# A change to a kernel

A Trainium2 kernel in raw Bass. Each change is traced through the code before it is run; then its result is given, and at the end why.

## The inputs

From the reference program:

~~~python
D_MODEL = 1024
BATCH = 1
SEQ = 1024
DEPTH = 2
DEC_BATCH = 8
DEC_SEQ = 1
PAST_LEN = 2048
PAGE_SIZE = 128
N_EVEN = (DEPTH + 1) // 2
N_ODD = DEPTH // 2
C_CONV = D_MODEL // 2
CONV_W = 3
H_FOX = 8
HD_FOX = (D_MODEL // 2) // H_FOX
D_FOX = H_FOX * HD_FOX
H_GLA = 4
DK_GLA = (D_MODEL // 2) // H_GLA
DV_GLA = D_MODEL // H_GLA
GATE_RANK = 16
GLA_TAU = 16.0
GLA_CHUNK = 64
D_FF = 4 * D_MODEL
Q_BLOCK = 128
EPS = 1e-6
kernel_name = "hybrid_conv_fox_gla_decoder_step"
~~~

The reference program's inputs, by name, type and shape:

~~~text
x_prompt: float32 [1, 1024, 1024]
x_sample: float32 [8, 1, 1024]
c_prompt: float32 [1, 1024]
c_sample: float32 [8, 1024]
cache_k: float32 [160, 1, 128, 8, 64]
cache_v: float32 [160, 1, 128, 8, 64]
cache_logf: float32 [160, 1, 128, 8]
page_table: int32 [8, 16]
state_conv: float32 [8, 1, 2, 512]
state_gla: float32 [8, 1, 4, 128, 256]
g_mix: float32 [2, 1024]
g_ffn: float32 [2, 1024]
w_ada: float32 [2, 1024, 6144]
b_ada: float32 [2, 6144]
w_in_even: float32 [1, 1024, 3080]
b_f: float32 [1, 8]
g_q: float32 [1, 64]
g_k: float32 [1, 64]
w_conv: float32 [1, 3, 512]
w_out_even: float32 [1, 1024, 1024]
w_in_odd: float32 [1, 1024, 3088]
w_gk: float32 [1, 16, 512]
b_gk: float32 [1, 512]
g_o: float32 [1, 256]
w_out_odd: float32 [1, 1024, 1024]
w_ff1: float32 [2, 1024, 4096]
w_ff2: float32 [2, 4096, 1024]
~~~

## The kernel

This version passes the check below. Parts that the changes do not touch are left out, as marked.

~~~python
from contextlib import ExitStack
import concourse.bass as bass
from concourse import mybir
F32 = mybir.dt.float32
F32R = mybir.dt.float32r
BF16 = mybir.dt.bfloat16
I32 = mybir.dt.int32
U32 = mybir.dt.uint32
ALU = mybir.AluOpType
ACT = mybir.ActivationFunctionType
X = mybir.AxisListType.X
ds = bass.ds
P = 128
D = 1024
KT = D // P
SEQ = 1024
NB = SEQ // P
NS = 8
T = NS + SEQ
CH = T // 3
NC = NS + 1
# ... lines 22 to 24 left out
NG, DK, DV = 4, 128, 256
CHUNK = 64
TAU = 16.0
# ... lines 28 to 30 left out
class V:
    def __init__(self, c, g=0, L=0):
        self.c, self.g, self.L = c, g, L
        self.v = c + g * L if L else c
    def plus(self, n):
        return V(self.c + n, self.g, self.L)
    def times(self, m):
        return V(self.c * m, self.g, self.L * m)
    @property
    def half(self):
        assert self.L % 2 == 0
        return V(self.c // 2, self.g, self.L // 2)
    @property
    def par(self):
        assert self.L % 2 == 0
        return self.c % 2
class Link:
    def __init__(self, eng, sem):
        self.eng, self.sem, self.n = eng, sem, V(0)
# ... lines 50 to 53 left out
def loop(eng, n, per, body, link=None, links=0, peel=0):
    for j in range(peel):
        body(V(j))
    n -= peel
    inner, body = body, lambda i: inner(i.plus(peel))
    full = n // per
    start = link.n if link else None
    if full > 1:
        with eng.Fori(0, full) as g:
            if link:
                link.n = V(start.c, g, per * links)
            for j in range(per):
                body(V(j, g, per))
            if link:
                assert link.n.c == start.c + per * links, (link.n.c - start.c, per)
        if link:
            link.n = V(start.c + full * per * links)
        done = full * per
    else:
        done = 0
    for j in range(done, n):
        body(V(j))
def build(nc, x_prompt, x_sample, c_prompt, c_sample, cache_k, cache_v, cache_logf, page_table, state_conv,
# ... lines 77 to 80 left out
    with ExitStack() as ctx:
        slab_start = (nc.sbuf_base + 31) // 32 * 32
        def at(name, shape, dt, offset):
            return nc.alloc_sbuf_tensor_at(name, shape, dt, offset=offset)
# ... lines 85 to 89 left out
        TILE = T * 4
        A0 = slab_start
        B0 = A0 + KT * TILE
        C0 = B0 + KT * TILE
# ... lines 94 to 96 left out
        def put(name, shape, dt=F32):
            o = top[0]
            top[0] += size(shape, dt)
            return at(name, shape, dt, o)
# ... lines 101 to 104 left out
        tmp = put("tmp", [P, 2, T])
        ident = put("ident", [P, P])
        ones = put("ones", [P, P])
        pairmask = put("pairmask", [P, P])
        eye8 = put("eye8", [P, 8, 8])
# ... lines 110 to 148 left out
        gob = put("gob", [P, DV])
        wgk = put("wgk", [P, NG * DK])
        bcum = put("bcum", [P, T])
        qe = put("qe", [P, T])
        ke = put("ke", [P, T])
        scanm = put("scanm", [P, SEQ])
        S = tmp[:, 0, 3 * DV:4 * DV]
        kdn = put("kdn", [P, 2, 2, P])
# ... lines 157 to 166 stand in the diff
        xT = at("xT", [P, KT, T], F32, A0)
        hh = at("hh", [P, KT, T], F32R, B0)
        hl = at("hl", [P, KT, T], F32R, C0)
        hid = [at(n, [P, 2, 2, T], F32R, F0 + i * 4 * TILE) for i, n in enumerate(("hid_hi", "hid_lo"))]
        ada = at("ada", [P, 4, KT, 512], F32, B0)
        xin = at("xin", [P, NB, D], F32, F0)
        vec1 = at("vec1", [P, P], F32, W0)
        vec2 = at("vec2", [16, P], F32, W0 + 512)
        c9 = at("c9", [NC, D], F32, W0 + 1024)
        c9e = at("c9e", [NC, D], F32, W0 + 1024 + 4096)
        xs = at("xs", [NS, D], F32, W0 + 1024 + 8192)
        sconv = at("sconv", [16, 512], F32, W0 + 1024 + 12288)
        scT = at("scT", [P, KT, NC], F32, W0 + 1024 + 12288 + 2048)
        modrow = at("modrow", [NC, 2, 512], F32, W0 + 16384)
# ... lines 181 to 186 stand in the diff
        ya = at("ya", [P, 4, T], F32, F0 + 16384)
        sq8 = at("sq8", [NS, 2, 512], F32, C0)
        crow = at("crow", [10, 512], F32, C0 + 8192)
        sqs = at("sqs", [P, 2, NB, NH * HD], F32, B0)
        qT = at("qT", [HD + 2, SEQ], F32, B0)
        kT = at("kT", [HD + 2, SEQ], F32, B0 + 4096)
        PT = at("PT", [P, NB * (NB + 1) // 2 * P], F32, B0 + 8192)
        rden = at("rden", [P, SEQ], F32, B0 + 26624)
        qbc = at("qbc", [P, 512], F32, B0 + 30720)
        mx8 = at("mx8", [P, 8], F32, B0 + 32768)
        small = at("small", [P, 32], F32, B0 + 32768 + 32)
# ... lines 198 to 200 left out
        LT = at("LT", [P, NH, P], F32, B0)
        TB = at("TB", [P, NH, P], F32, B0 + 4096)
        LN = at("LN", [8, NH, P], F32, B0 + 8192)
        ptot = at("ptot", [P, NH], F32, B0 + 12288)
# ... lines 205 to 216 stand in the diff
        def acc(par):
            return ps[:, 3 * par:3 * par + 3, 0:CH]
        def thirds(ap):
            return ap.rearrange("p (c n) -> p c n", c=3)
        def sem(name):
            return ctx.enter_context(nc.semaphore(name))
# ... lines 223 to 228 left out
        acc_done = sem("acc_done")
        acc_free = [sem("acc_free0"), sem("acc_free1")]
        passed = sem("passed")
# ... lines 232 to 243 left out
        sq_ready = sem("sq_ready")
# ... lines 245 to 251 left out
        x_spilled = sem("x_spilled")
# ... lines 253 to 304 left out
        gb_rs = sem("gb_rs")
        gb_out = sem("gb_out")
        g_stored = sem("g_stored")
# ... lines 308 to 324 stand in the diff
        wie = w_in_even[0].rearrange("(k p) n -> p k n", p=P)
        woe = w_out_even[0].rearrange("(k p) n -> p k n", p=P)
        wio = w_in_odd[0].rearrange("(k p) n -> p k n", p=P)
        woo = w_out_odd[0].rearrange("(k p) n -> p k n", p=P)
        E_IN, O_IN = w_in_even.shape[2], w_in_odd.shape[2]
        U_IN, U_OUT, U_MLP = [0, 97], [25, 122], [33, 130]
        T_NORM, T_IN, T_OUT, T_MLP = [0, 34, 195, 229], [1, 196], [26, 221], [35, 230]
# ... lines 332 to 339 left out
        def all_read(eng, t):
            eng.wait_ge(acc_free[0], (t + 1) // 2)
            eng.wait_ge(acc_free[1], t // 2)
        def done(t, nn):
            return t.plus(1 - nn).v
        @block.sync
        def _(sp):
# ... lines 347 to 372 left out
            def load_unit(u, src):
                if u.c >= 2 or u.L:
                    sp.wait_ge(w_split, u.plus(-1).v)
                sp.sem_inc(passed, 1)
                dst = stage[:, u.c % 2, :]
                if len(src.shape) == 3:
                    dst = dst.rearrange("p (k n) -> p k n", n=P)
                sp.dma_start(dst, src).then_inc(w_loaded[u.par], 16)
            def in_units(base, w, col, n, per=4):
                loop(sp, n, per, lambda i: load_unit(i.plus(base), w[:, :, ds(i.times(P).plus(col).v, P)]), peel=2)
            def mlp_units(l):
                base = U_MLP[l]
# ... lines 385 to 424 left out
            def load_pages(b):
                if b.c or b.L:
                    sp.wait_ge(k_used, b.times(8).v)
                sp.sem_inc(passed, 1)
                sp.dma_start(qbc[:, :], qstore[ds(b.v, 1), :].to_broadcast([P, 512])).then_inc(qbc_in, 16)
                for j in range(16):
# ... lines 431 to 435 left out
                    sp.sem_inc(passed, 1)
# ... lines 437 to 443 left out
            sp.wait_ge(x_spilled, 16)
            sp.wait_ge(y_ready, KT)
            sp.dma_start(xT[:, :, :], xstore.rearrange("p (k n) -> p k n", k=KT)).then_inc(x_back, 16)
            for i in (6, 7):
                load_unit(V(U_OUT[0] + i), woe[:, :, i * P:(i + 1) * P])
            mlp_units(0)
            sp.wait_ge(gate_cleared, 1)
            sp.dma_start(gob[:, :], g_o.to_broadcast([P, DV])).then_inc(gate_loaded, 16)
            sp.dma_start(wgk[P - 16:P, :], w_gk[0]).then_inc(gate_loaded, 16)
# ... lines 453 to 472 stand in the diff
                sp.dma_start(y_prompt[0, b * P:(b + 1) * P, :], ynat[:, b, :]).then_inc(outs, 16)
            sp.wait_ge(y_kept, NB + 1)
            sp.dma_start(y_sample.rearrange("b s d -> (b s) d"), ysn[:, :]).then_inc(outs, 16)
            sp.wait_ge(outs, 16 * (NB + 1))
            sp.wait_ge(gla_stored, 16 * NG)
# ... lines 478 to 495 left out
        def _(pool):
# ... lines 497 to 523 left out
            def split(u, used=None):
                if used is None and u.c >= 4:
                    used = V(used_at[u.c - 4])
                if used is not None:
                    pool.wait_ge(acc_done, used.v)
                pool.wait_ge(w_loaded[u.par], u.half.times(16).plus(16).v)
                pool.sem_inc(passed, 1)
# ... lines 531 to 536 left out
            for l in range(DEPTH):
# ... lines 538 to 543 left out
                if l == 0:
                    pool.wait_ge(prep_dve, 6)
                    def head(h):
# ... lines 547 to 550 left out
                        pool.sem_inc(passed, 1)
                        link(pool.tensor_copy(Psum[:, :], PT[:, 0:SEQ]))
                        for j in range(1, NB):
                            pool.wait_ge(a_p, n.plus(2 + sum(1 for q in key_pieces if 1 <= q[0] <= j)).v)
                            o = Psum[:, j * P:SEQ]
                            add = pool.tensor_tensor(o, o, PT[:, key_at[j]:key_at[j] + SEQ - j * P], ALU.add)
# ... lines 557 to 572 left out
                base, done = U_MLP[l], T_MLP[l] - 2 * l - 2
# ... lines 574 to 582 left out
        def _(pe):
            def turn(out, in_):
                k = in_.shape[0]
                return pe.transpose(out, in_, ident[0:k, 0:k])
# ... lines 587 to 598 left out
            def gemm(u, t):
                pe.wait_ge(w_split, u.plus(1).v)
                s = u.c % 4
                product(t, [(whi[:, s, k * P:(k + 1) * P], wlo[:, s, k * P:(k + 1) * P], hh[:, k, :], hl[:, k, :])
                            for k in range(KT)])
# ... lines 604 to 766 left out
            def head(h, odd):
                n = h.times(NP)
                first = not (h.c or h.L)
# ... lines 770 to 773 left out
                pe.sem_inc(passed, 1)
# ... lines 775 to 777 left out
                if not first:
                    pe.wait_ge(a_p, n.v)
                    pe.sem_inc(passed, 1)
# ... lines 781 to 785 left out
                for p, (i, c, lo, w) in enumerate(query_pieces):
                    if p >= 2:
                        pe.wait_ge(a_max, n.plus(p - 1).v)
                    pe.sem_inc(passed, 1)
# ... lines 790 to 800 left out
                pe.sem_inc(passed, 1)
# ... lines 802 to 807 left out
                def scores(p):
# ... lines 809 to 811 left out
                    pe.sem_inc(passed, 1)
# ... lines 813 to 819 left out
                pe.wait_ge(vp_ready, h.half.plus(1).v if h.L else h.c // 2 + 1)
                if not odd and not first:
                    pe.wait_ge(a_pair, h.half.v)
                for p, (j, c, lo, w) in enumerate(key_pieces):
# ... lines 824 to 826 left out
                    pe.sem_inc(passed, 1)
# ... lines 828 to 833 left out
                pe.sem_inc(passed, 1)
# ... lines 835 to 850 left out
            gemm_pair(V(U_IN[1]), V(T_IN[1]), h_ready, 2)
            loop(pe, 6, 4, lambda i: gemm(i.plus(U_IN[1] + 2), i.plus(T_IN[1] + 2)), peel=2)
            gemm(V(U_IN[1] + 8), V(T_IN[1] + 8))
            def values(i):
# ... lines 855 to 860 stand in the diff
                    last = pe.matmul(ps[:, c, 0:CH], wgh[:, :], tmp[:, 1, c * CH:(c + 1) * CH], start=True, stop=True)
                last.then_inc(g_pe, 1)
                pe.wait_ge(g_dve, h.times(6).plus(6).v)
                n = h.times(NB)
                first = not (h.c or h.L)
                def scores(b):
                    cols = slice(NS + b * P, NS + (b + 1) * P)
                    pe.matmul(ps[:, 0, 0:P], ke[:, cols], qe[:, cols], start=True, stop=True).then_inc(gb_a, 1)
                    turn(ps[:, 1, 0:P], bcum[:, cols]).then_inc(gb_a, 1)
                def turned(b):
                    m = n.plus(b)
                    pe.wait_ge(gb_out, m.plus(1).v)
                    if b or not first:
                        pe.wait_ge(g_trk, m.v)
                    pe.sem_inc(passed, 1)
                    for e in range(2):
                        last = turn(ps[:, 6, e * P:(e + 1) * P],
                                    tmp[:, 0, DV * (b % 2) + e * P:DV * (b % 2) + (e + 1) * P])
                    last.then_inc(g_tr, 1)
                scores(0)
                for b in range(NB):
                    m = n.plus(b)
                    pe.wait_ge(gb_scores, m.plus(1).v)
                    pe.wait_ge(gb_kd, m.plus(1).v)
# ... lines 885 to 890 stand in the diff
                    O = ps[:, 2 + b % 2, 0:DV]
                    pe.matmul(O, aT[:, b % 2, :], v, start=True, stop=False, skip_group_check=True)
                    state = h.times(2 * NB + 1).plus(2 * b + 1)
                    pe.matmul(ps[:, 4, 0:DV], kdn[:, b % 2, 0, :], v, start=True, stop=True).then_inc(gb_kv, 1)
                    pe.wait_ge(gb_state, state.v)
                    pe.matmul(ps[:, 5, 0:DV], kdn[:, b % 2, 1, :], v, start=True, stop=True).then_inc(gb_kv, 1)
                    for c in range(2):
                        half = slice(CHUNK * c, CHUNK * (c + 1))
                        if c:
                            if b:
                                turned(b - 1)
# ... lines 902 to 933 stand in the diff
            all_read(pe, T_MLP[1] + 160)
            for b in range(NB + 1):
                if b >= 2:
                    pe.wait_ge(y_kept, b - 1)
                for k in range(KT):
                    if b < NB:
                        last = turn(ps[:, 2 * (b % 2) + k // 4, (k % 4) * P:(k % 4 + 1) * P],
# ... lines 941 to 945 left out
        def _(act):
            link = Link(act, act_link)
            def rsqrt(out, in_, n, sem, read=None, read_count=None):
                if read is None:
                    link(act.activation(out, in_, ACT.Ln, bias=eps[0:out.shape[0], 0:1], scale=1.0 / n))
                else:
                    act.activation(out, in_, ACT.Ln, bias=eps[0:out.shape[0], 0:1], scale=1.0 / n).then_inc(read, 1)
                    act.wait_ge(read, read_count)
                act.activation(out, out, ACT.Exp, scale=-0.5).then_inc(sem, 1)
            def norm(n, last_tiles=None):
                l, w = n // 2, n % 2
                for k in range(KT):
                    if last_tiles is not None:
                        t = V(last_tiles + k)
                        act.wait_ge(acc_free[t.par], t.half.plus(1).v)
                    if k >= 3:
                        act.wait_ge(sq_added, (KT - 1) * n + k - 2)
                    act.activation(tmp[:, k % 2, :] if k else sqsum[:, :], xT[:, k, :], ACT.Square).then_inc(sq_ready, 1)
# ... lines 964 to 966 left out
                for k in range(KT):
                    act.wait_ge(norm_scaled, KT * n + k + 1)
                    link(act.activation(tmp[:, k % 2, NS:T], tmp[:, k % 2, NS:T], ACT.Identity,
                                        bias=modT[:, l, 24 * w + k, NS:NC], scale=gain[:, n, k, NS:NC]))
                    act.wait_ge(norm_affine, KT * n + k + 1)
                    act.activation(hh[:, k, :], tmp[:, k % 2, :], ACT.Copy).then_inc(norm_hi, 1)
            def token_tile(i, t, nn, keep):
                act.wait_ge(acc_done, done(t, nn))
                if i.c >= 2 or i.L:
                    act.wait_ge(nat_done, i.plus(-1).v)
                act.activation(thirds(tmp[:, i.c % 2, :]), acc(t.par), ACT.Copy).then_inc(tmp_full, 1)
                act.activation(keep, ps[:, 3 * t.par, 0:NS], ACT.Copy).then_inc(acc_free[t.par], 1)
            def mlp(l):
                t0, nn = T_MLP[l], 2 * l + 2
                def up(i, t):
                    for j in range(2):
                        q = i.times(2).plus(2 * NPAIR * l + j)
                        act.wait_ge(acc_done, done(t.plus(j), nn))
# ... lines 985 to 987 left out
                        act.activation(thirds(tmp[:, j, :]), acc(tt.par), ACT.Relu).then_inc(acc_free[tt.par], 1)
                        act.wait_ge(hid_squared, q.plus(1).v)
                        act.activation(hid[0][:, i.c % 2, j, :], tmp[:, j, :], ACT.Copy).then_inc(hid_hi_ready, 1)
# ... lines 991 to 993 left out
            act.activation(c9e[:, :], c9[:, :], ACT.Exp, scale=-1.0).then_inc(silu_pos, 1)
            for k in range(KT):
                act.wait_ge(xt_done, k + 1)
                act.activation(xT[:, k, NS:T].rearrange("p (a n) -> p a n", a=2),
                               ps[:, 2 + 2 * (k % 2):4 + 2 * (k % 2), :], ACT.Copy).then_inc(xt_kept, 1)
            act.wait_ge(xt_kept, KT)
            def modulation(i):
# ... lines 1001 to 1003 left out
                act.activation(modrow[:, i.c % 2, :], ps[0:NC, 6 + i.c % 2, :], ACT.Copy).then_inc(mod_rows, 1)
# ... lines 1005 to 1007 left out
            def residual_out(l):
                act.wait_ge(h_ready, KT * (2 * l + 1))
                act.dma_start(xstore.rearrange("p (k n) -> p k n", k=KT), xT[:, :, :]).then_inc(x_spilled, 16)
            residual_out(0)
            loop(act, 12, 2, lambda i: token_tile(i, i.plus(T_IN[0]), 1, sF[:, ds(i.v, 1), :].rearrange("p a n -> p (a n)")), peel=2)
            def conv(c):
                t = c.times(3).plus(T_IN[0] + 12)
                act.wait_ge(acc_done, done(t, 1))
                if c.c < 2 and not c.L:
                    act.wait_ge(nat_done, 12)
                else:
                    u = c.times(3).plus(T_IN[0] + 12 - 6 + 1)
                    act.wait_ge(acc_free[u.par], u.half.plus(1).v)
                act.activation(thirds(tmp[:, c.c % 2, :]), acc(t.par), ACT.Copy).then_inc(acc_free[t.par], 1)
# ... lines 1022 to 1032 left out
            act.activation(lft[:, :, :], lft[:, :, :], ACT.Ln, bias=1.0).then_inc(prep_act, 1)
            act.wait_ge(prep_dve, 4)
            rsqrt(rsq[:, :], rsq[:, :], HD, prep_act)
            def sequence(b):
                act.wait_ge(d_dve, b.times(6).plus(2 + 3).v)
                act.activation(PBx[:, :, :], PBx[:, :, :], ACT.Exp).then_inc(d_act, 1)
            def head(h, odd):
                n = h.times(NP)
                first = not (h.c or h.L)
# ... lines 1042 to 1045 left out
                act.activation(qT[:, :].rearrange("p (a n) -> p a n", a=2), ps[0:HD + 2, 4:6, :], ACT.Copy).then_inc(a_q, 1)
# ... lines 1047 to 1052 left out
                for p, (j, c, lo, w) in enumerate(key_pieces):
                    act.wait_ge(a_st, n.plus(p + 1).v)
                    o = key_at[j] + lo - j * P
                    act.activation(PT[:, o:o + w], ps[:, 4 + p % 2, 0:w], ACT.Exp).then_inc(a_p, 1)
                act.wait_ge(a_den, h.plus(1).v)
                if not odd and not first:
                    act.wait_ge(a_pair, h.half.v)
                act.activation(rden[rows, :].rearrange("p (a n) -> p a n", a=2), ps[rows, 0:2, :], ACT.Ln).then_inc(a_lnd, 1)
            def pair(p):
# ... lines 1062 to 1064 left out
                act.activation(rden[:, :], rden[:, :], ACT.Exp, scale=-1.0).then_inc(a_rden, 1)
# ... lines 1066 to 1069 left out
            for k in range(4):
                act.activation(hh[:, k, :], ya[:, k, :], ACT.Copy).then_inc(y_hi, 1)
            act.activation(hh[:, 4:8, 0:NS], ysam[:, :, :], ACT.Copy).then_inc(y_hi, 1)
            for c in range(4):
                act.activation(hh[:, 4 + c, NS:T].rearrange("p (b n) -> p b n", n=P), QK[:, 0, :, c * P:(c + 1) * P],
                               ACT.Copy).then_inc(y_hi, 1)
# ... lines 1076 to 1079 left out
            def query_or_key(i, k):
                t = i.plus(T_IN[1] + 4 * k)
                act.wait_ge(acc_done, done(t, 3))
                if not k and not i.c and not i.L:
                    act.wait_ge(x_spilled, 32)
                act.activation(qk1[:, ds(i.times(2).plus(k).v, 1), :].rearrange("p o (c n) -> p (o c) n", c=3),
                               acc(t.par), ACT.Copy).then_inc(acc_free[t.par], 1)
            for k in range(2):
                loop(act, 4, 2, lambda i: query_or_key(i, k), peel=2 if k == 0 else 0)
            loop(act, 8, 2, lambda i: token_tile(i.plus(13), i.plus(T_IN[1] + 8), 3,
                                                 vs_f[:, ds(i.v, 1), :].rearrange("p a n -> p (a n)")))
            t = V(T_IN[1] + 16)
# ... lines 1092 to 1097 stand in the diff
                link(act.activation(tmp[:, 0, :], tmp[:, 0, :], ACT.Exp))
                act.activation(tmp[:, 0, :], tmp[:, 0, :], ACT.Ln, bias=1.0).then_inc(g_act, 1)
# ... lines 1100 to 1105 stand in the diff
                act.wait_ge(g_dve, g.plus(5).v)
                act.activation(tmp[:, 0, NS:T], tmp[:, 0, NS:T], ACT.Exp, scale=1.0 / TAU).then_inc(g_act, 1)
                first = not (h.c or h.L)
                def keys(b):
                    m = h.times(NB).plus(b)
                    act.wait_ge(gb_a, m.times(2).plus(2).v)
                    if b >= 2 or not first:
# ... lines 1113 to 1155 stand in the diff
            norm(3, T_OUT[1])
            mlp(1)
            act.wait_ge(g_stored, 16 * NG)
        @block.vector
        def _(dve):
            link = Link(dve, dve_link)
            tt, stt = dve.tensor_tensor, dve.scalar_tensor_tensor
            def add_square(n, k):
                dve.wait_ge(sq_ready, KT * n + k + 1)
                tt(sqsum[:, :], sqsum[:, :], tmp[:, k % 2, :], ALU.add).then_inc(sq_added, 1)
                dve.wait_ge(sq_added, (KT - 1) * n + k)
            def norm(n):
# ... lines 1168 to 1171 left out
                def low(k):
                    dve.wait_ge(norm_hi, KT * n + k + 1)
                    tt(hl[:, k, :], tmp[:, k % 2, :], hh[:, k, :].bitcast(F32), ALU.subtract).then_inc(h_ready, 1)
                for k in range(KT):
                    if k >= 2:
                        dve.wait_ge(h_ready, KT * n + k - 1)
                    tt(tmp[:, k % 2, :], xT[:, k, :], rstd[:, :], ALU.mult).then_inc(norm_scaled, 1)
# ... lines 1179 to 1188 left out
            def residual(t, nn, f, l, comp):
                dve.wait_ge(acc_done, done(t, nn))
# ... lines 1191 to 1197 left out
                stt(out=x2, in0=ps[:, s + 1:s + 3, 0:CH], scalar=modT[:, l, m, NS:NC], in1=x2,
                    op0=ALU.mult, op1=ALU.add).then_inc(acc_free[t.par], 1)
                dve.wait_ge(acc_free[t.par], t.half.plus(1).v)
# ... lines 1201 to 1206 left out
            def mlp(l):
                t0, nn = T_MLP[l], 2 * l + 2
                def up(i, t):
                    for j in range(2):
                        q = i.times(2).plus(2 * NPAIR * l + j)
                        tj = t.plus(j)
                        dve.wait_ge(acc_free[tj.par], tj.half.plus(1).v)
                        tt(tmp[:, j, :], tmp[:, j, :], tmp[:, j, :], ALU.mult).then_inc(hid_squared, 1)
# ... lines 1215 to 1241 left out
            def modulation(i):
                dve.wait_ge(mod_turned, i.plus(1).v)
                n = i.times(4).v
                tt(modA[:, ds(n, 4), :], ps[:, 4 + i.c % 2, 0:4 * NC].rearrange("p (f c) -> p f c", f=4),
                   vecT[:, ds(n, 4)].unsqueeze(2).to_broadcast([P, 4, NC]), ALU.add).then_inc(ada_kept, 1)
# ... lines 1247 to 1340 left out
            def sequence_scores(b):
# ... lines 1342 to 1352 left out
                dve.tensor_reduce(mx8[:, :], sc[:, :, :].rearrange("p g h -> p h g"), X, ALU.max).then_inc(d_dve, 1)
                dve.wait_ge(d_pe, b.times(4).plus(2 + 1).v)
                link(dve.tensor_reduce(small[0:8, 0:1], ps[0:8, 7, 0:P], X, ALU.max))
                dve.tensor_scalar(small[0:8, 8:16], ident[0:8, 0:8], small[0:8, 0:1], None, ALU.mult).then_inc(d_dve, 1)
# ... lines 1357 to 1360 left out
            def sequence_sums(b):
                dve.wait_ge(d_act, b.plus(1).v)
                dve.tensor_reduce(small[:, 16:24], PBx[:, :, :].rearrange("p g h -> p h g"), X, ALU.add).then_inc(d_dve, 1)
# ... lines 1364 to 1373 left out
            def head(h):
                n = h.times(NP)
                first = not (h.c or h.L)
# ... lines 1377 to 1384 left out
                for p, (i, c, lo, w) in enumerate(query_pieces):
                    dve.wait_ge(a_s, n.plus(p + 1).v)
                    dve.tensor_reduce(peaks[:, i, c:c + 1], ps[:, 4 + p % 2, 0:w], X, ALU.max).then_inc(a_max, 1)
# ... lines 1388 to 1421 left out
            dve.memset(kdn[:, :, :, :], 0.0)
            dve.memset(wgk[:, :], 0.0).then_inc(gate_cleared, 1)
            link(dve.memset(scanm[:, :], 1.0))
# ... lines 1425 to 1444 stand in the diff
                dve.wait_ge(g_act, h.times(4).plus(2).v)
                stt(out=qe[:, NS:T], in0=qh[:, NS:T], scalar=DK ** -0.5, in1=tmp[:, 0, NS:T], op0=ALU.mult, op1=ALU.mult
                    ).then_inc(g_dve, 1)
                dve.wait_ge(g_act, h.times(4).plus(3).v)
                link(tt(ke[:, NS:T], kh[:, NS:T], tmp[:, 0, NS:T], ALU.mult))
# ... lines 1450 to 1457 stand in the diff
                dve.memset(S[:, :], 0.0).then_inc(gb_state, 1)
                def masked(b):
# ... lines 1460 to 1464 left out
                def scaled(b):
                    m = h.times(NB).plus(b)
                    dve.wait_ge(gb_rs, m.plus(1).v)
                    if b >= 2:
# ... lines 1469 to 1474 stand in the diff
                    if b + 1 < NB:
# ... lines 1476 to 1530 stand in the diff
                tt(hl[:, k, :], qk1[:, k, :], hh[:, k, :].bitcast(F32), ALU.subtract).then_inc(y_ready, 1)
            out_proj(1)
# ... lines 1533 to 1562 left out
~~~

## The check

Each version is built for the chip and then run in the instruction-level simulator with its race detector on. The run must end, and the outputs must be finite and agree with the reference within bounds. A version can fail by a data race, a semaphore race, a deadlock, NaN or inf, wrong values, a read of memory that it has not written, or a refusal by the build. The simulator fills memory that was never written with NaN and refuses most reads of bytes that still belong to an earlier tile.

## Change 1, to the kernel above

~~~diff
--- before.py
+++ after.py
@@ -157,10 +157,8 @@
         aT = put("aT", [P, 2, P])
         wgh = put("wgh", [P, P])
         dec = put("dec", [P, 16])
-        dec_s = put("dec_s", [P, NG, NS])
-        qks = put("qks", [P, 8, NS])
+        dec_s = put("dec_s", [P, NS])
         vs_f = put("vs_f", [P, 8, NS])
-        rs_f = put("rs_f", [P, 8, NS])
         ss1 = put("ss1", [P, 2, 2])
         ss8 = put("ss8", [NS, NG])
         assert top[0] <= nc.sbuf_usable_end, top[0] - nc.sbuf_usable_end
@@ -181,6 +179,7 @@
         rstd = at("rstd", [P, T], F32, F0)
         sqsum = at("sqsum", [P, T], F32, F0 + TILE)
         qstore = nc.dram_tensor("qstore", (NS, 512), F32, kind="Internal").ap()
+        rstore = nc.dram_tensor("rstore", (P, KT * T), F32, kind="Internal").ap()
         xstore = nc.dram_tensor("xstore", (P, KT * T), F32, kind="Internal").ap()
         QK = at("QK", [P, 2, NB, NH * HD], F32, A0)
         Vn = at("Vn", [P, NB, NH * HD], F32, F0)
@@ -205,12 +204,13 @@
         pages = at("pages", [P, 8, 2, 512], F32, C0)
         qk1 = at("qk1", [P, KT, T], F32, A0)
         Vo = at("Vo", [P, NB, D], F32, F0)
-        sst = at("sst", [P, NS, DV], F32, B0)
-        sout = at("sout", [P, NS, DV], F32, B0 + 8192)
-        kmask = at("kmask", [NS, NS, P], F32, B0 + 16384)
-        qmask = at("qmask", [P, NS, NS], F32, B0 + 20480)
-        kvnat = at("kvnat", [NS, NG * DK + D], F32, B0 + 20736)
-        osn = at("osn", [NS, D], F32, B0 + 26880)
+        rT = at("rT", [P, KT, T], F32, B0)
+        sst = at("sst", [P, NS, DV], F32, C0)
+        sout = at("sout", [P, NS, DV], F32, C0 + 8192)
+        kmask = at("kmask", [NS, NS, P], F32, C0 + 16384)
+        qmask = at("qmask", [P, NS, NS], F32, C0 + 20480)
+        kvnat = at("kvnat", [NS, NG * DK + D], F32, C0 + 20736)
+        osn = at("osn", [NS, D], F32, C0 + 26880)
         ynat = at("ynat", [P, NB, D], F32, F0)
         ysn = at("ysn", [NS, D], F32, B0)
         ps = ctx.enter_context(nc.psum_tensor("ps", [P, 8, 512], F32))
@@ -308,17 +308,23 @@
         gate_cleared = sem("gate_cleared")
         gate_loaded = sem("gate_loaded")
         r_exp = sem("r_exp")
-        r_done = sem("r_done")
-        s_act = sem("s_act")
-        s_ss = sem("s_ss")
+        r_stored = [sem("r_stored0"), sem("r_stored1")]
+        r_in = sem("r_in")
+        s_in = sem("s_in")
+        s_turned = sem("s_turned")
+        s_kv = sem("s_kv")
+        s_masks = sem("s_masks")
+        s_outer = sem("s_outer")
+        s_new = sem("s_new")
         s_out = sem("s_out")
+        s_added = sem("s_added")
+        s_squares = sem("s_squares")
+        s_rs = sem("s_rs")
+        s_scaled = sem("s_scaled")
         gla_stored = sem("gla_stored")
         y_s = sem("y_s")
         g_tr = sem("g_tr")
         g_trk = sem("g_trk")
-        s_in = sem("s_in")
-        s_pe = sem("s_pe")
-        s_dve = sem("s_dve")
         y_turned = sem("y_turned")
         y_kept = sem("y_kept")
         block = ctx.enter_context(nc.Block())
@@ -453,20 +459,23 @@
             in_units(U_IN[1], wio, 0, 16)
             load_unit(V(U_IN[1] + 16), wio[:, :, O_IN - P:O_IN])
             in_units(U_IN[1] + 17, wio, 2048, 8)
-            sp.wait_ge(x_spilled, 32)
+            for i in range(6):
+                load_unit(V(U_OUT[1] + i), woo[:, :, i * P:(i + 1) * P])
+            for i in range(2):
+                sp.wait_ge(r_stored[i], 16 * KT // 2)
+            all_read(sp, T_IN[1] + 25)
+            sp.dma_start(rT[:, :, :], rstore.rearrange("p (k n) -> p k n", k=KT)).then_inc(r_in, 16)
             for h in range(NG):
                 if h:
-                    sp.wait_ge(s_dve, 10 * h)
-                else:
-                    all_read(sp, T_IN[1] + 25)
+                    sp.wait_ge(s_new, NS * h)
                 sp.dma_start(sst[:, :, :], state_gla[:, 0, h].rearrange("b k v -> k b v")).then_inc(s_in, 16)
-                sp.wait_ge(s_dve, 10 * h + 10)
+                sp.wait_ge(s_new, NS * (h + 1))
                 sp.dma_start(gla_sample[:, 0, h].rearrange("b k v -> k b v"), sout[:, :, :]).then_inc(gla_stored, 16)
-            load_unit(V(U_OUT[1]), woo[:, :, 0:P])
-            load_unit(V(U_OUT[1] + 1), woo[:, :, P:2 * P])
+            sp.wait_ge(x_spilled, 32)
             sp.wait_ge(y_ready, 2 * KT)
             sp.dma_start(xT[:, :, :], xstore.rearrange("p (k n) -> p k n", k=KT)).then_inc(x_back, 16)
-            in_units(U_OUT[1] + 2, woo, 256, 6)
+            for i in (6, 7):
+                load_unit(V(U_OUT[1] + i), woo[:, :, i * P:(i + 1) * P])
             mlp_units(1)
             for b in range(NB):
                 sp.wait_ge(y_kept, b + 1)
@@ -855,6 +864,13 @@
                 gemm(i.plus(U_IN[1] + 9), i.plus(T_IN[1] + 9))
                 to_tokens(i.plus(13))
             loop(pe, 8, 4, values)
+            loop(pe, 8, 4, lambda i: gemm(i.plus(U_IN[1] + 17), i.plus(T_IN[1] + 17)))
+            all_read(pe, T_IN[1] + 25)
+            for i in range(12):
+                last = turn(ps[0:NS, i // 4, (i % 4) * P:(i % 4 + 1) * P],
+                            qk1[:, 2 * i + 1, 0:NS] if i < 4 else vs_f[:, i - 4, :])
+            last.then_inc(s_turned, 1)
+            pe.wait_ge(s_kv, 1)
             def gla_head(h):
                 pe.wait_ge(g_dve, h.times(6).plus(1).v)
                 for c in range(3):
@@ -885,6 +901,13 @@
                     pe.sem_inc(passed, 1)
                     if b + 1 < NB:
                         scores(b + 1)
+                    if b == 0:
+                        pe.wait_ge(s_masks, h.plus(1).v)
+                    if b or not first:
+                        pe.wait_ge(s_added, h.times(NS).plus(b).v)
+                    pe.sem_inc(passed, 1)
+                    pe.matmul(ps[:, 7, 0:DV], kmask[:, b, :], kvnat[:, ds(h.times(DV).plus(NG * DK).v, DV)],
+                              start=True, stop=True).then_inc(s_outer, 1)
                     v = Vo[:, b, ds(h.times(DV).v, DV)]
                     if b >= 2 or not first:
                         pe.wait_ge(gb_out, m.plus(-1).v)
@@ -902,32 +925,16 @@
                             pe.wait_ge(gb_state, state.plus(1).v)
                         pe.matmul(O[half, :], qe[:, NS + b * P + CHUNK * c:NS + b * P + CHUNK * (c + 1)], S[:, :],
                                   start=False, stop=(c == 1), skip_group_check=True).then_inc(gb_inter, 1)
+                    pe.wait_ge(s_new, h.times(NS).plus(b + 1).v)
+                    pe.sem_inc(passed, 1)
+                    pe.matmul(ps[0:NS, 7, DV:2 * DV], qmask[:, b, :], sout[:, b, :], start=True, stop=True
+                              ).then_inc(s_out, 1)
                 turned(NB - 1)
-            all_read(pe, T_IN[1] + 17)
             loop(pe, NG, 1, gla_head, peel=1)
-            loop(pe, 8, 4, lambda i: gemm(i.plus(U_IN[1] + 17), i.plus(T_IN[1] + 17)))
-            all_read(pe, T_IN[1] + 25)
-            for i in range(12):
-                last = turn(ps[0:NS, i // 4, (i % 4) * P:(i % 4 + 1) * P], qks[:, 4 + i, :] if i < 4 else vs_f[:, i - 4, :])
-            last.then_inc(s_pe, 1)
-            for h in range(NG):
-                pe.wait_ge(s_dve, 1 + 10 * h + 1)
-                for b in range(NS):
-                    def outer(b):
-                        pe.matmul(ps[:, 3 + b % 2, 0:DV], kmask[:, b, :], kvnat[:, 512 + h * DV:512 + (h + 1) * DV],
-                                  start=True, stop=True).then_inc(s_pe, 1)
-                    if b == 0:
-                        outer(0)
-                        outer(1)
-                    pe.wait_ge(s_dve, 1 + 10 * h + 1 + b + 1)
-                    pe.matmul(ps[0:NS, 5, 0:DV], qmask[:, b, :], sout[:, b, :], start=(b == 0), stop=(b == NS - 1)
-                              ).then_inc(s_out, 1)
-                    if b + 2 < NS:
-                        outer(b + 2)
-            pe.wait_ge(s_dve, 42)
+            pe.wait_ge(s_scaled, 1)
             for k in range(KT):
                 last = turn(ps[:, 6, NS * k:NS * (k + 1)], osn[:, k * P:(k + 1) * P])
-            last.then_inc(s_pe, 1)
+            last.then_inc(s_turned, 1)
             out_proj(1)
             norm(3)
             mlp(1)
@@ -1092,6 +1099,18 @@
             act.wait_ge(acc_done, done(t, 3))
             act.wait_ge(nat_done, 21)
             act.activation(thirds(tmp[:, 1, :]), acc(t.par), ACT.Copy).then_inc(acc_free[t.par], 1)
+            def gate(f):
+                t = f.plus(T_IN[1] + 17)
+                act.wait_ge(acc_done, done(t, 3))
+                if f.c >= 2 or f.L:
+                    act.wait_ge(r_stored[f.par], f.half.times(16).v)
+                r = (qe, ke)[f.c % 2][:, :]
+                link(act.activation(thirds(r), acc(t.par), ACT.Exp, scale=-1.0))
+                link(act.activation(r, r, ACT.Ln, bias=1.0))
+                act.activation(r, r, ACT.Exp, scale=-1.0).then_inc(r_exp, 1)
+                act.wait_ge(acc_free[t.par], t.half.plus(1).v)
+                act.dma_start(rstore[:, ds(f.times(T).v, T)], r).then_inc(r_stored[f.par], 16)
+            loop(act, KT, 2, gate, link, 2, peel=2)
             def gla_head(h):
                 g = h.times(6)
                 act.wait_ge(g_dve, g.plus(2).v)
@@ -1100,6 +1119,7 @@
                 act.wait_ge(g_dve, g.plus(3).v)
                 act.activation(dec[:, :], bcum[:, NS:T].rearrange("p (c r) -> p c r", r=CHUNK)[:, :, CHUNK - 1], ACT.Exp,
                                scale=1.0 / TAU)
+                act.activation(dec_s[:, :], dec_s[:, :], ACT.Exp, scale=1.0 / TAU)
                 act.activation(tmp[:, 0, NS:T], bcum[:, NS:T], ACT.Exp, scale=1.0 / TAU).then_inc(g_act, 1)
                 act.wait_ge(g_dve, g.plus(4).v)
                 act.activation(tmp[:, 0, NS:T], bcum[:, NS:T], ACT.Exp, scale=-1.0 / TAU).then_inc(g_act, 1)
@@ -1113,43 +1133,23 @@
                         act.wait_ge(gb_kv, m.times(2).plus(-2).v)
                     act.activation(kdn[0:CHUNK, b % 2, 0, :], ps[0:CHUNK, 1, 0:P], ACT.Copy)
                     act.activation(kdn[CHUNK:P, b % 2, 1, :], ps[CHUNK:P, 1, 0:P], ACT.Copy).then_inc(gb_kd, 1)
-                def kept(b):
-                    act.wait_ge(g_tr, h.times(NB).plus(b + 1).v)
-                    act.activation(qk1[:, ds(h.times(2).v, 2), NS + b * P:NS + (b + 1) * P],
-                                   ps[:, 6, 0:2 * P].rearrange("p (e n) -> p e n", e=2), ACT.Copy).then_inc(g_trk, 1)
                 keys(0)
                 for b in range(NB):
                     m = h.times(NB).plus(b)
                     if b + 1 < NB:
                         keys(b + 1)
-                    if b:
-                        kept(b - 1)
                     act.wait_ge(gb_inter, m.times(2).plus(2).v)
                     if b >= 2 or not first:
                         act.wait_ge(gb_out, m.plus(-1).v)
                     link(act.activation(tmp[:, 0, 2 * DV:3 * DV], ps[:, 2 + b % 2, 0:DV], ACT.Square,
                                         accum_out=ss1[:, b % 2, 0:1]))
                     rsqrt(ss1[:, b % 2, 1:2], ss1[:, b % 2, 0:1], DV, gb_rs)
-                kept(NB - 1)
                 act.wait_ge(gb_state, h.times(2 * NB + 1).plus(2 * NB + 1).v)
                 act.dma_start(gla_prompt[0, 0, ds(h.v, 1)].rearrange("o k v -> (o k) v"), S[:, :]).then_inc(g_stored, 16)
             loop(act, NG, 1, gla_head, link, 1 + 2 * NB, peel=1)
-            def gate(f):
-                t = f.plus(T_IN[1] + 17)
-                act.wait_ge(acc_done, done(t, 3))
-                if f.c >= 2 or f.L:
-                    act.wait_ge(r_done, f.plus(-1).v)
-                r = tmp[:, f.c % 2, :]
-                link(act.activation(thirds(r), acc(t.par), ACT.Exp, scale=-1.0))
-                link(act.activation(r, r, ACT.Ln, bias=1.0))
-                act.activation(r, r, ACT.Exp, scale=-1.0).then_inc(r_exp, 1)
-            act.wait_ge(g_stored, 16 * NG)
-            loop(act, KT, 2, gate, link, 2, peel=2)
-            act.activation(dec_s[:, :, :], dec_s[:, :, :], ACT.Exp, scale=1.0 / TAU).then_inc(s_act, 1)
-            act.wait_ge(s_ss, 1)
-            rsqrt(ss8[:, :], ss8[:, :], DV, s_act)
+            act.wait_ge(s_squares, 1)
+            rsqrt(ss8[:, :], ss8[:, :], DV, s_rs)
             act.wait_ge(y_s, 1)
-            act.wait_ge(r_done, KT)
             act.wait_ge(gla_stored, 16 * NG)
             for k in range(KT):
                 act.activation(hh[:, k, :], qk1[:, k, :], ACT.Copy).then_inc(y_hi, 1)
@@ -1425,20 +1425,33 @@
             link(dve.memset(scanm[:, :].rearrange("p (c r) -> p c r", r=CHUNK)[:, :, 0:1], 0.0))
             norm(2)
             loop(dve, 8, 2, lambda i: token_tile(i.plus(13), Vo[:, :, ds(i.times(P).v, P)]))
+            def gate(f):
+                t = f.plus(T_IN[1] + 17)
+                r = (qe, ke)[f.c % 2][:, :]
+                dve.wait_ge(r_exp, f.plus(1).v)
+                tt(thirds(r), thirds(r), acc(t.par), ALU.mult).then_inc(acc_free[t.par], 1)
+            loop(dve, KT, 2, gate)
+            all_read(dve, T_IN[1] + 25)
+            dve.wait_ge(s_turned, 1)
+            dve.tensor_copy(kvnat[:, :], ps[0:NS, 0:3, :].rearrange("p a n -> p (a n)")).then_inc(s_kv, 1)
+            dve.wait_ge(s_kv, 1)
+            link(dve.memset(osn[:, :], 0.0))
+            for i in range(2):
+                dve.wait_ge(r_stored[i], 16 * KT // 2)
             def gla_head(h):
                 g = h.times(6)
-                hc = h.v
                 z = ke
                 if h.c or h.L:
                     dve.wait_ge(g_stored, h.times(16).v)
                     dve.wait_ge(g_tr, h.times(NB).v)
+                    dve.wait_ge(s_new, h.times(NS).v)
                 dve.tensor_copy(wgh[:, :], wgk[:, ds(h.times(DK).v, DK)]).then_inc(g_dve, 1)
                 dve.wait_ge(g_pe, h.plus(1).v)
                 link(dve.tensor_scalar(thirds(z[:, :]), ps[:, 0:3, 0:CH], vecT[:, ds(h.plus(140).v, 1)], None, ALU.add))
                 stt(out=tmp[:, 0, :], in0=z[:, :], scalar=-1.0, in1=z[:, :], op0=ALU.mult, op1=ALU.min).then_inc(g_dve, 1)
                 dve.wait_ge(g_act, h.times(4).plus(1).v)
                 link(stt(out=z[:, :], in0=z[:, :], scalar=0.0, in1=tmp[:, 0, :], op0=ALU.min, op1=ALU.subtract))
-                dve.tensor_copy(dec_s[:, ds(hc, 1), :].rearrange("p o n -> p (o n)"), z[:, 0:NS])
+                dve.tensor_copy(dec_s[:, :], z[:, 0:NS])
                 dve.tensor_tensor_scan(bcum[:, NS:T], scanm[:, :], z[:, NS:T], 0.0, ALU.mult, ALU.add).then_inc(g_dve, 1)
                 qh = qk1[:, ds(h.times(2).v, 1), :].rearrange("p o n -> p (o n)")
                 kh = qk1[:, ds(h.times(2).plus(1).v, 1), :].rearrange("p o n -> p (o n)")
@@ -1450,8 +1463,10 @@
                 bc = bcum[:, NS:T].rearrange("p (c r) -> p c r", r=CHUNK)
                 tt(tmp[:, 0, NS:T].rearrange("p (c r) -> p c r", r=CHUNK),
                    bc[:, :, CHUNK - 1:CHUNK].to_broadcast([P, SEQ // CHUNK, CHUNK]), bc, ALU.subtract).then_inc(g_dve, 1)
-                dve.tensor_copy(qks[:, ds(hc, 1), :].rearrange("p o n -> p (o n)"), qh[:, 0:NS])
-                dve.tensor_copy(qks[:, ds(h.plus(4).v, 1), :].rearrange("p o n -> p (o n)"), kh[:, 0:NS])
+                tt(kmask[:, :, :], kvnat[:, ds(h.times(DK).v, DK)].unsqueeze(1).to_broadcast([NS, NS, DK]),
+                   ident[0:NS, 0:NS].unsqueeze(2).to_broadcast([NS, NS, DK]), ALU.mult)
+                stt(out=qmask[:, :, :], in0=qh[:, 0:NS].unsqueeze(1).to_broadcast([P, NS, NS]), scalar=DK ** -0.5,
+                    in1=eye8[:, :, :], op0=ALU.mult, op1=ALU.mult).then_inc(s_masks, 1)
                 dve.wait_ge(g_act, h.times(4).plus(4).v)
                 tt(bcum[:, NS:T], kh[:, NS:T], tmp[:, 0, NS:T], ALU.mult).then_inc(g_dve, 1)
                 dve.wait_ge(g_dve, g.plus(6).v)
@@ -1469,6 +1484,24 @@
                         dve.wait_ge(g_tr, m.plus(-1).v)
                     stt(out=tmp[:, 0, DV * (b % 2):DV * (b % 2 + 1)], in0=ps[:, 2 + b % 2, 0:DV],
                         scalar=ss1[:, b % 2, 1:2], in1=gob[:, :], op0=ALU.mult, op1=ALU.mult).then_inc(gb_out, 1)
+                def kept(b):
+                    dve.wait_ge(g_tr, h.times(NB).plus(b + 1).v)
+                    o = (slice(None), ds(h.times(2).v, 2), slice(NS + b * P, NS + (b + 1) * P))
+                    tt(qk1[o], ps[:, 6, 0:2 * P].rearrange("p (e n) -> p e n", e=2), rT[o], ALU.mult).then_inc(g_trk, 1)
+                def sample_state(b):
+                    n = h.times(NS).plus(b + 1)
+                    dve.wait_ge(s_outer, n.v)
+                    stt(out=sout[:, b, :], in0=sst[:, b, :], scalar=dec_s[:, b:b + 1], in1=ps[:, 7, 0:DV],
+                        op0=ALU.mult, op1=ALU.add).then_inc(s_new, 1)
+                def sample_output(b):
+                    n = h.times(NS).plus(b + 1)
+                    dve.wait_ge(s_out, n.v)
+                    o = osn[:, ds(h.times(DV).v, DV)]
+                    tt(o, o, ps[0:NS, 7, DV:2 * DV], ALU.add).then_inc(s_added, 1)
+                    dve.wait_ge(s_added, n.v)
+                dve.wait_ge(s_in, h.times(16).plus(16).v)
+                if h.c or h.L:
+                    dve.wait_ge(gla_stored, h.times(16).v)
                 masked(0)
                 for b in range(NB):
                     m = h.times(NB).plus(b)
@@ -1476,55 +1509,31 @@
                         masked(b + 1)
                     if b:
                         scaled(b - 1)
+                    sample_state(b)
                     for c in range(2):
                         dve.wait_ge(gb_kv, m.times(2).plus(c + 1).v)
                         dve.wait_ge(gb_inter, m.times(2).plus(c + 1).v)
                         dve.wait_ge(gb_state, h.times(2 * NB + 1).plus(2 * b + c + 1).v)
                         stt(out=S[:, :], in0=S[:, :], scalar=dec[:, 2 * b + c:2 * b + c + 1], in1=ps[:, 4 + c, 0:DV],
                             op0=ALU.mult, op1=ALU.add).then_inc(gb_state, 1)
+                    if b:
+                        kept(b - 1)
+                    sample_output(b)
                 scaled(NB - 1)
+                kept(NB - 1)
             dve.wait_ge(gate_loaded, 32)
+            dve.wait_ge(r_in, 16)
             loop(dve, NG, 1, gla_head, link, 3, peel=1)
-            def gate(f):
-                t = f.plus(T_IN[1] + 17)
-                r = tmp[:, f.c % 2, :]
-                dve.wait_ge(r_exp, f.plus(1).v)
-                tt(thirds(r), thirds(r), acc(t.par), ALU.mult).then_inc(acc_free[t.par], 1)
-                dve.wait_ge(acc_free[t.par], t.half.plus(1).v)
-                dve.tensor_copy(rs_f[:, ds(f.v, 1), :].rearrange("p o n -> p (o n)"), r[:, 0:NS])
-                o = qk1[:, ds(f.v, 1), NS:T].rearrange("p o n -> p (o n)")
-                tt(o, o, r[:, NS:T], ALU.mult).then_inc(r_done, 1)
             dve.wait_ge(g_trk, NG * NB)
-            loop(dve, KT, 2, gate)
-            dve.wait_ge(s_pe, 1)
-            dve.tensor_copy(kvnat[:, :], ps[0:NS, 0:3, :].rearrange("p a n -> p (a n)")).then_inc(s_dve, 1)
-            dve.wait_ge(s_dve, 1)
-            dve.wait_ge(s_act, 1)
-            for h in range(NG):
-                base = 1 + 10 * h
-                tt(kmask[:, :, :], kvnat[:, h * DK:(h + 1) * DK].unsqueeze(1).to_broadcast([NS, NS, DK]),
-                   ident[0:NS, 0:NS].unsqueeze(2).to_broadcast([NS, NS, DK]), ALU.mult)
-                stt(out=qmask[:, :, :], in0=qks[:, h, :].unsqueeze(1).to_broadcast([P, NS, NS]), scalar=DK ** -0.5,
-                    in1=eye8[:, :, :], op0=ALU.mult, op1=ALU.mult).then_inc(s_dve, 1)
-                dve.wait_ge(s_in, 16 * (h + 1))
-                if h:
-                    dve.wait_ge(gla_stored, 16 * h)
-                for b in range(NS):
-                    dve.wait_ge(s_pe, 1 + 8 * h + b + 1)
-                    stt(out=sout[:, b, :], in0=sst[:, b, :], scalar=dec_s[:, h, b:b + 1], in1=ps[:, 3 + b % 2, 0:DV],
-                        op0=ALU.mult, op1=ALU.add).then_inc(s_dve, 1)
-                dve.wait_ge(s_out, 8 * (h + 1))
-                dve.tensor_copy(osn[:, h * DV:(h + 1) * DV], ps[0:NS, 5, 0:DV]).then_inc(s_dve, 1)
-            dve.wait_ge(s_dve, 41)
             sq = kmask[:, :, :].rearrange("p a n -> p (a n)")
             link(tt(sq, osn[:, :], osn[:, :], ALU.mult))
-            dve.tensor_reduce(ss8[:, :], sq.rearrange("p (h v) -> p h v", v=DV), X, ALU.add).then_inc(s_ss, 1)
-            dve.wait_ge(s_act, 2)
+            dve.tensor_reduce(ss8[:, :], sq.rearrange("p (h v) -> p h v", v=DV), X, ALU.add).then_inc(s_squares, 1)
+            dve.wait_ge(s_rs, 1)
             o3 = osn[:, :].rearrange("p (h v) -> p h v", v=DV)
             link(tt(o3, o3, ss8[:, :].unsqueeze(2).to_broadcast([NS, NG, DV]), ALU.mult))
-            tt(o3, o3, gob[0:NS, :].unsqueeze(1).to_broadcast([NS, NG, DV]), ALU.mult).then_inc(s_dve, 1)
-            dve.wait_ge(s_pe, 34)
-            tt(qk1[:, :, 0:NS], ps[:, 6, 0:NS * KT].rearrange("p (k n) -> p k n", k=KT), rs_f[:, :, :], ALU.mult
+            tt(o3, o3, gob[0:NS, :].unsqueeze(1).to_broadcast([NS, NG, DV]), ALU.mult).then_inc(s_scaled, 1)
+            dve.wait_ge(s_turned, 2)
+            tt(qk1[:, :, 0:NS], ps[:, 6, 0:NS * KT].rearrange("p (k n) -> p k n", k=KT), rT[:, :, 0:NS], ALU.mult
                ).then_inc(y_s, 1)
             for k in range(KT):
                 dve.wait_ge(y_hi, KT + 1 + k + 1)
~~~

### Trace

1. Hunks in order.
 - Allocations: `dec_s` shrinks to [P, NS]; `qks` and `rs_f` go.
 - DRAM `rstore` is added.
 - `rT` is placed at B0 (hh bytes); `sst`, `sout`, `kmask`, `qmask`, `kvnat` and `osn` move to C0 (hl bytes).
 - Semaphores: `r_stored[2]`, `r_in`, `s_turned`, `s_kv`, `s_masks`, `s_outer`, `s_new`, `s_added`, `s_squares`, `s_rs` and `s_scaled` replace `r_done`, `s_act`, `s_ss`, `s_pe` and `s_dve`.
 - sync: six out units load early, then `rT`, then the four sample states.
 - PE: gate gemms and the 12 turns come before the heads; sample products run inside each head in bank 7.
 - ACT: `gate` moves before the heads, uses qe/ke and stores to `rstore`; `kept` goes, and so does `act.wait_ge(g_stored, 16 * NG)`.
 - DVE: gate, kvnat copy and osn memset precede the heads; masks, `sample_state`, `sample_output` and `kept` join the head.

2. Layout. KT*TILE = 8*4128 = 33024 bytes. From C0: sst 0–8192, sout to 16384, kmask to 20480, qmask to 20736, kvnat (1536*4 = 6144) to 26880, osn to 30976. All fits without overlap. rT fills B0 exactly. The put area shrinks.

3. Weight units. U_OUT[1] = 122. `load_unit` of 127 waits for `w_split` 126, so unit 125 must be split; its slot needs unit 121, the last gate gemm. That does not wait for the out projection. Units 128 and 129 stay after `y_ready`. No cycle forms here.

4. Gate loop. f=0 is t=213, par 1: ACT waits `acc_free[1]` >= 107, which is DVE's increment for tile 213 (odd tiles 1..213 number 107). The DMA then reads qe. At f=2, ACT waits `r_stored[0]` >= 16 before rewriting qe. At f=7 it waits for `r_stored[1]` >= 48. The total is 64 each, matching `16 * KT // 2`. Link count is 2 per tile, 4 per trip, as the assertion wants. tmp[:, 1], the low-rank gate input, is no longer touched by the gates, so the heads still find it.

5. Does rT overwrite hh while PE reads? `all_read(sp, T_IN[1] + 25)` asks for 111 and 110, exactly tiles 0..220. All gemms are then finished, and hl is free as well. DVE waits both `r_stored` before ke is rewritten in head 0, and `r_in` before `kept` reads rT.

6. Turns. The 12 outputs fill banks 0–2; key tile 2i+1 matches `qk1[... i.times(2).plus(k)]` with k=1. DVE copies 1536 columns, and `s_kv` holds PE back from banks 0–2. It also follows DVE's last token reads, so banks 6 and 7 are free.

7. Bank 7. outer(b) waits `s_added` h*8+b, so the previous output was read; DVE's `sample_state` reads columns 0–255; PE waits `s_new` before writing columns 256–511; `sample_output` reads after `s_out`. Both products use start and stop, and neither needs bits kept from the other. PE and DVE never overlap in the bank.

8. Can a head cycle? At b=0 PE issues scores(1) before outer(0), and DVE sets `s_masks` before masked(0). At b=4, PE's turned(3) needs `gb_out` for scaled(3), issued earlier in DVE's trip 4, and `g_trk` for kept(2), issued in trip 3. At b=7, PE issues the last output product before turned(7), and DVE runs sample_output(7), scaled(7), kept(7). Nothing waits on itself.

9. Head-to-head reuse. kmask: DVE has waited `s_outer`. qmask and sout: DVE has waited `s_out`, plus `gla_stored` 16h for the store. sst: sync waits `s_new` 8h. dec_s: copied before the scan that raises g_dve to g+3, which ACT awaits; DVE awaits g_act 4h+2 before use.

10. Values. `qmask[:, b, :]` has only column b, so each product gives row b and zeros elsewhere; osn is zeroed, then summed. `kept` multiplies transposed tiles 2h, 2h+1 by the same rT tiles. Sample columns multiply `rT[:, :, 0:NS]` at the end. ACT overwrites hh only after `y_s`, so rT has been read.

11. Removed waits. `r_done` guarded tmp and qk1; `y_s` now covers qk1. The removed `act.wait_ge(g_stored, 16 * NG)` guarded what? Each head ends with `act.dma_start(gla_prompt..., S[:, :]).then_inc(g_stored, 16)`, and `S = tmp[:, 0, 3 * DV:4 * DV]`, i.e. elements 768–1023 of tmp row 0. DVE's head start waits `g_stored` at 16, 32, 48 for h = 1, 2, 3. The fourth store, count 64, has no head after it.

12. Who writes tmp[:, 0, 768:1024] after head 3? ACT does the ss8 rsqrt, waits `y_s` and `gla_stored`, copies qk1 into hh, then enters `norm(3, T_OUT[1])`. There at k=2 it runs `act.activation(tmp[:, k % 2, :] ..., ACT.Square)` on the whole of tmp row 0. The waits on the way are `acc_free`, `sq_added`, `y_s` and `gla_stored`. Does any of them imply `g_stored` 64? `gla_stored` belongs to sync's sample-state stores, a different semaphore. PE, DVE and sync show no wait for 64. The only printed one is `act.wait_ge(g_stored, 16 * NG)` after `mlp(1)`, past the writes.

13. Does the issuing queue order it? The Trainium skill on DMA says that the completion semaphore is the ordering an author has; ACT's issue of the DMA does not show that its read of S has finished. So the store's read of S and the later tmp write are unordered, though in time the out projection probably separates them. The bodies of `out_proj` and parts of `residual` are left out; they serve both layers, and nothing printed puts such a wait in them.

14. Weighing. The layout, gate counts, bank 7 and head order all close. The remaining fault is the last head's state store against norm 3's write of tmp row 0, a write-after-read with no chain on any schedule, since the wait that closed it was deleted with the old gate block. A detector that goes by ordering should report it even where the timing keeps the data intact. The forecast is a data race, with some chance that an unprinted wait covers it.

Verdict before the run: it fails with a data race (chance of passing: 17 in 100).

### Result

The version failed with a data race.

~~~text
RaceCondition: Single-core race (core 0)
WRITE(tmp_52) without proper synchronization with prior op READ(tmp_52) that updates g_stored to 64, but this WRITE only waited on g_stored >= 48. The prior op is SDMA packets on HWDGE queue of Activation (qActDynamicHW) engines 0,1,2,3,4,5,6,7,8,9,10,11,12,13,14,15 (#13 on engine 0).
Prior Instruction I-11755 : ACT DMACopy out=[dt.float32@out_10_dram_set:R[Activation_tmp_11753][[256, 128], [1, 256]], R64[Activation_bcreg1_lo:Activation_bcreg1_hi]] in=[dt.float32@tmp_52_set+768:[[2064, 128], [1, 256]], R64[Activation_bcreg1_lo:Activation_bcreg1_hi]] queue=qActDynamicHW mode=Copy oob_is_err=True cce_op=AluOpType.bypass single_packet=False ant_dge_precooked=True  update:S[g_stored]+=16
Current Instruction I-11777 : ACT Activation wait:S[acc_free1]>=112 out=[dt.float32@tmp_52_set:[[2064, 128], [1, 1032]]] in=[dt.float32@xT_107_set+2064:[[8256, 128], [1, 1032]], 0, 1, 0] func=ActivationFunctionType.Square  update:S[sq_ready]++1
~~~

## Why change 1 failed

Another version passed the same check. Against the failing version:

~~~diff
--- before.py
+++ after.py
@@ -1151,11 +1151,11 @@
             rsqrt(ss8[:, :], ss8[:, :], DV, s_rs)
             act.wait_ge(y_s, 1)
             act.wait_ge(gla_stored, 16 * NG)
+            act.wait_ge(g_stored, 16 * NG)
             for k in range(KT):
                 act.activation(hh[:, k, :], qk1[:, k, :], ACT.Copy).then_inc(y_hi, 1)
             norm(3, T_OUT[1])
             mlp(1)
-            act.wait_ge(g_stored, 16 * NG)
         @block.vector
         def _(dve):
             link = Link(dve, dve_link)
~~~

The last head's `act.dma_start(gla_prompt..., S[:, :]).then_inc(g_stored, 16)` reads S, which is `tmp[:, 0, 3 * DV:4 * DV]`, elements 768 to 1023 of tmp row 0; the message shows that offset as `+768`. It brings `g_stored` to 64. The DVE head start waits only `h.times(16)`, at most 48 at h = 3.

ACT then runs `norm(3, T_OUT[1])`. At k = 2 the Square writes all 1032 elements of `tmp[:, 0, :]`. I-11777 reads xT at 2064 = 2 * 1032 and waits `acc_free1` >= 112, which is tile 223. `act.wait_ge(g_stored, 16 * NG)` stands only after `mlp(1)`. In the kernel before the change, another copy of it stood ahead of `loop(act, KT, 2, gate, link, 2, peel=2)`; the change deleted that copy.

The rule is in the message and in the Trainium skill's DMA page: the full completion semaphore shows that a DMA has finished with its bytes. Issue from the same engine does not.

The repair waits for 64 before the `hh` copies, hence before `norm(3)`. That is a real order, so it cures the fault. On a chip the access is equally unordered. The final sample work and the first three tiles of the out projection (221 to 223) lie between, so the store has likely read S by then; whether data would be lost is not run.

The trace in hindsight. The forecast was right. Steps 11 to 13 decided it: the deleted wait, the maximum of 48 from the heads, and the k = 2 Square.

Step 12 has one false item. It says "The waits on the way are `acc_free`, `sq_added`, `y_s` and `gla_stored`", but `sq_added` is awaited only under `if k >= 3`, so not before the k = 2 write; `s_squares` is on the way and is missing from the list. The finding does not change.

Step 13 rested on left-out bodies of `out_proj` and `residual`. The message settles that doubt: the write had "only waited on g_stored >= 48". The other counts recomputed here, 107, 48, 64, 111 and 110, hold.

To carry over. When a block is moved or deleted, take each wait that went with it and find the next writer of the bytes it protected. A per-iteration wait at a loop's head that asks for the stores of all earlier iterations covers every DMA store but the last, so that one still needs a wait before an engine writes the buffer again.
